# A change to a kernel

A Trainium2 kernel in raw Bass. Each change is traced through the code before it is run; then its result is given, and at the end why.

## The inputs

From the reference program:

~~~python
D_MODEL = 2048
BATCH = 1
SEQ = 256
DEPTH = 1
GLA_HEADS = 4
GLA_DK = 256
GLA_DV = 512
GLA_GATE_RANK = 16
GLA_GATE_TEMP = 16.0
GLA_CHUNK = 64
DSA_HEADS = 16
DSA_HEAD_DIM = 128
IDX_HEADS = 16
IDX_DIM = 64
DSA_TOPK = 256
DSA_QBLOCK = 128
MEM_LEN = 256
XATTN_HEADS = 4
XATTN_HEAD_DIM = D_MODEL // XATTN_HEADS
PEER_HEADS = 8
PEER_NKEYS = 128
PEER_NEXPERTS = PEER_NKEYS * PEER_NKEYS
PEER_KEY_DIM = 256
PEER_HALF = PEER_KEY_DIM // 2
PEER_TOPK = 16
PEER_BLOCK = 64
ROPE_THETA = 10000.0
RMS_EPS = 1e-6
IN_WIDTHS = (
    GLA_HEADS * GLA_DK,
    GLA_HEADS * GLA_DK,
    GLA_HEADS * GLA_DV,
    GLA_HEADS * GLA_DV,
    GLA_GATE_RANK,
    DSA_HEADS * DSA_HEAD_DIM,
    DSA_HEAD_DIM,
    DSA_HEAD_DIM,
    IDX_HEADS * IDX_DIM,
    IDX_DIM,
    IDX_HEADS,
    D_MODEL,
    D_MODEL,
)
IN_DIM = sum(IN_WIDTHS)
kernel_name = "hybrid_gla_dsa_peer_block"
_drawn_inputs = setup_inputs
def setup_inputs(seed: int = 0) -> dict:
    key = jax.random.key(seed)
    ks = jax.random.split(key, 24)
    f32 = jnp.float32
    D = D_MODEL
    L = DEPTH
    def nrm(k, shape, scale):
        return jax.random.normal(k, shape, f32) * scale
    def gain(k, shape):
        return 1.0 + 0.02 * jax.random.normal(k, shape, f32)
    return {
        "x": nrm(ks[0], (BATCH, SEQ, D), 1.0),
        "mem": nrm(ks[1], (BATCH, MEM_LEN, D), 1.0),
        "positions": jnp.broadcast_to(jnp.arange(SEQ, dtype=jnp.int32), (BATCH, SEQ)),
        "norm_mix_g": gain(ks[2], (L, D)),
        "w_in": nrm(ks[3], (L, D, IN_DIM), D ** -0.5),
        "gla_gate_w2": nrm(ks[4], (L, GLA_GATE_RANK, GLA_HEADS * GLA_DK), GLA_GATE_RANK ** -0.5),
        "gla_gate_b": nrm(ks[5], (L, GLA_HEADS * GLA_DK), 0.1),
        "gla_head_norm_g": gain(ks[6], (L, GLA_HEADS, GLA_DV)),
        "w_proj_gla": nrm(ks[7], (L, GLA_HEADS * GLA_DV, D), (GLA_HEADS * GLA_DV) ** -0.5),
        "w_proj_dsa": nrm(ks[8], (L, DSA_HEADS * DSA_HEAD_DIM, D), (DSA_HEADS * DSA_HEAD_DIM) ** -0.5),
        "w_out": nrm(ks[9], (L, D, D), D ** -0.5),
        "norm_x_g": gain(ks[10], (L, D)),
        "norm_mem_g": gain(ks[11], (L, D)),
        "w_xq": nrm(ks[12], (L, D, XATTN_HEADS * XATTN_HEAD_DIM), D ** -0.5),
        "w_xk": nrm(ks[13], (L, D, XATTN_HEADS * XATTN_HEAD_DIM), D ** -0.5),
        "w_xv": nrm(ks[14], (L, D, XATTN_HEADS * XATTN_HEAD_DIM), D ** -0.5),
        "w_xo": nrm(ks[15], (L, XATTN_HEADS * XATTN_HEAD_DIM, D), (XATTN_HEADS * XATTN_HEAD_DIM) ** -0.5),
        "norm_ffn_g": gain(ks[16], (L, D)),
        "peer_wq": nrm(ks[17], (L, D, PEER_HEADS * PEER_KEY_DIM), D ** -0.5),
        "peer_sub_keys": nrm(ks[18], (L, PEER_HEADS, 2, PEER_NKEYS, PEER_HALF), PEER_HALF ** -0.5),
        "peer_u": nrm(ks[19], (L, PEER_NEXPERTS, D), D ** -0.5),
        "peer_v": nrm(ks[20], (L, PEER_NEXPERTS, D), 0.5),
        "norm_final_g": gain(ks[21], (D,)),
    }
def setup_inputs(seed=0):
    import zlib
    import numpy as np
    out = dict(_drawn_inputs(seed))
    spreads = {}
    factors = {'gla_head_norm_g': 2.787,
     'norm_x_g': 4.819,
     'norm_mem_g': 3.886,
     'norm_final_g': 7.622,
     'norm_ffn_g': 5.867}
    for name, (base, spread) in spreads.items():
        noise = np.random.default_rng([zlib.crc32(name.encode()), seed]).standard_normal(out[name].shape)
        drawn = base * np.exp(spread * noise) if base else spread * noise
        out[name] = jnp.asarray(drawn.astype(out[name].dtype))
    for name, factor in factors.items():
        out[name] = (out[name] * factor).astype(out[name].dtype)
    return out
~~~

## The kernel

This version passes the check below. Parts that the changes do not touch are left out, as marked.

~~~python
from contextlib import ExitStack, contextmanager
import numpy as np
import concourse.bass as bass
from concourse import mybir
F32 = mybir.dt.float32
F32R = mybir.dt.float32r
I32 = mybir.dt.int32
U32 = mybir.dt.uint32
ALU = mybir.AluOpType
ACT = mybir.ActivationFunctionType
AX = mybir.AxisListType
P = 128
T = 256
TT = T // P
D = 2048
KT = D // P
CH = 256
UQ = 4
UK = KT // UQ
EPS = 1e-6
GLA_H, DK, DV, RANK = 4, 256, 512, 16
GATE_TEMP = 16.0
DSA_H, DH, IDX_H, IDX_D = 16, 128, 16, 64
TOPK = min(256, T // 4)
XH, XD = 4, D // 4
PEER_H, NKEYS, PTOP = 8, 128, 16
GROUPS = TT * PEER_H
RING = 8
BATCH = 4
VCOLS = D // 2
SPREAD = 16
COL = {}
_at = 0
for _name, _w in (("g_q", GLA_H * DK), ("g_k", GLA_H * DK), ("g_v", GLA_H * DV), ("g_r", GLA_H * DV), ("g_low", RANK),
                  ("d_q", DSA_H * DH), ("d_k", DH), ("d_v", DH), ("i_q", IDX_H * IDX_D), ("i_k", IDX_D), ("i_w", IDX_H),
                  ("gate_a", D), ("gate_b", D)):
    COL[_name] = _at
    _at += _w
IN_DIM = _at
IQ = 0
DQ = IQ + 2
GB = DQ + 4
GL = GB + 8
GA = GL + 12
XK = GA + 8
WO = XK + 4
XV = WO + 4
XQ = XV + 4
XO = XQ + 4
PQ = XO + 4
END = PQ + 4
LEVELS = (64, 32, 16, 8, 4, 2, 1)
C_IDENT = 0
C_MASK = P
C_COLS = C_MASK + P * len(LEVELS)
C_IOTA = C_COLS + 8
C_END = C_IOTA + NKEYS
INV_D, SGN_D, INV_I, SGN_I, EPSC = range(C_COLS, C_COLS + 5)
G_MIX, G_X, G_MEM, G_FFN, G_HEAD, G_BIAS, G_ROWS = 0, 16, 32, 48, 64, 80, 88
TWO_PI_1 = 6.28125
TWO_PI_2 = 0.00193500518798828125
TWO_PI_3 = 2 * np.pi - TWO_PI_1 - TWO_PI_2
ROUND = 1.5 * 2.0 ** 23
PI = 3.1415925
HIDDEN = -1.0e38
TAKEN = -3.0e38
NEG = -1.0e30
def constants():
    c = np.zeros((P, C_END), np.float32)
    c[:, C_IDENT:C_IDENT + P] = np.eye(P, dtype=np.float32)
    j, i = np.arange(P)[:, None], np.arange(P)[None, :]
    for n, m in enumerate(LEVELS):
        c[:, C_MASK + n * P:C_MASK + (n + 1) * P] = (j // (2 * m) == i // (2 * m)) & (j % (2 * m) < m) & (i % (2 * m) >= m)
# ... lines 74 to 79 left out
    c[:, C_IOTA:] = np.arange(NKEYS, dtype=np.float32)
    return c
class Chain:
    def __init__(self, eng, sem, apart):
        self.eng, self.sem, self.apart, self.base, self.n = eng, sem, apart, 0, 0
    def __call__(self, ins):
        ins.then_inc(self.sem, 1)
        self.n += 1
        self.apart(self.sem, self.base + self.n)
# ... lines 89 to 109 left out
def hybrid_block(nc, a):
    ctx = ExitStack()
    sems = {}
    def sem(name):
        if name not in sems:
            sems[name] = ctx.enter_context(nc.semaphore(name))
        return sems[name]
    base = (nc.sbuf_base + 63) // 64 * 64
    K = 1024
    def sb(name, shape, at, dt=F32):
        return nc.alloc_sbuf_tensor_at("b_" + name, [P] + list(shape), dt, offset=base + int(at))[:]
    RAW, HI, LO, ACTV, ATTN, HT, SCR, MRG, WRK, SML = (0, 32 * K, 48 * K, 64 * K, 96 * K, 128 * K, 144 * K, 160 * K,
# ... lines 122 to 177 left out
    sims = sb("sims", [GROUPS, 2, NKEYS], SCR)
    R = MRG + 4 * K
    sc = sb("sc", [2, NKEYS], R)
    sc2 = sb("sc2", [2, NKEYS], R + K)
    cand = sb("cand", [PTOP, PTOP], R + 2 * K)
    cand2 = sb("cand2", [PTOP, PTOP], R + 3 * K)
    u_ring = sb("u_ring", [RING, D], ACTV)
    spread = sb("spread", [T, NKEYS], RAW)
    row_hot = sb("row_hot", [RING, NKEYS], MRG)
    col_hot = sb("col_hot", [SPREAD, NKEYS], MRG + 8 * K)
    e_hi = sb("e_hi", [2, BATCH, T], MRG, F32R)
    e_lo = sb("e_lo", [2, BATCH, T], MRG + 8 * K, F32R)
    v_raw = sb("v_raw", [4, VCOLS], HT)
    v_hi = sb("v_hi", [2, VCOLS], SCR, F32R)
    v_lo = sb("v_lo", [2, VCOLS], SCR + 8 * K, F32R)
    gfin = sb("gfin", [D], HT)
    consts = sb("consts", [C_END], SML)
    s1 = SML + 4 * ((C_END + 7) // 8 * 8)
    ones = sb("ones", [T], s1)
    gains = sb("gains", [G_ROWS], s1 + K)
    g_low = sb("g_low", [T], s1 + K + 384)
    rstd = sb("rstd", [T], s1 + 2 * K + 384)
    masked = sb("masked", [TT, P], s1 + 3 * K + 384)
    sg = sb("sg", [2, 2, T], s1 + 4 * K + 384)
    gain_rows = sb("gain_rows", [P], s1 + 4 * K + 384)
    w2 = sb("w2", [GLA_H * DK], WRK + 11.5 * K)
    isel_all = sb("isel_all", [2, GROUPS * PTOP], s1 + 4 * K + 384)
    w_all = sb("w_all", [GROUPS * PTOP], s1 + 6 * K + 384)
    turned = sb("turned", [3, T], SML + 4 * C_MASK)
    onehot = sb("onehot", [PTOP, PTOP], s1)
    idx_all = sb("idx_all", [GROUPS * PTOP], s1 + K + 384, U32)
    gates_all = sb("gates_all", [GROUPS * PTOP], s1 + 2 * K + 384)
    s0 = s1 + 3 * K + 384
    tv = sb("tv", [2, PTOP], s0)
    ti = sb("ti", [2, PTOP], s0 + 128, U32)
    tif = sb("tif", [2, PTOP], s0 + 256)
    cv = sb("cv", [PTOP], s0 + 384)
    ci = sb("ci", [PTOP], s0 + 448, U32)
    cpart = sb("cpart", [2, PTOP], s0 + 512, U32)
    cpartf = sb("cpartf", [2, PTOP], s0 + 640)
    s2 = s1 + 8 * K + 384
    negmax = sb("negmax", [8], s2)
    psums = sb("psums", [8], s2 + 32)
    prec = sb("prec", [8], s2 + 64)
    gsum = sb("gsum", [8], s2 + 96)
    stat = sb("stat", [8], s2 + 128)
    egate = sb("egate", [PTOP], s2 + 160)
    dots = sb("dots", [PTOP], s2 + 224)
    gelu = sb("gelu", [PTOP], s2 + 288)
    stage_idx = sb("stage_idx", [4, PTOP], s2 + 416, U32)
    assert base + s2 + 672 <= nc.sbuf_usable_end
    ident = consts[:, C_IDENT:C_IDENT + P]
    def const(n):
        return consts[:, n:n + 1]
    def mask(n):
        return consts[:, C_MASK + n * P:C_MASK + (n + 1) * P]
    bank = [nc.alloc_psum_tensor(f"bank{n}", [P, 512], F32)[:] for n in range(8)]
    proj = [bank[c].rearrange("p (n t) -> p n t", n=2) for c in range(2)]
    w_landed = [sem(f"w_landed{s}") for s in range(2 * UQ)]
    w_high = sem("w_high")
    w_split = sem("w_split")
    units_used = sem("units_used")
    bank_free = [sem(f"bank_free{c}") for c in range(2)]
    def unit(p, c, q=0):
        return 8 * p + 4 * c + q
    def halves(x, m):
        return x.rearrange("p a (n s m) -> p (a n) s m", s=2, m=m)
    def load_pair(sp, apart, p, sources):
        for c, (w, col) in enumerate(sources):
            rows = w.rearrange("(q k p) n -> q p k n", q=UQ, p=P)
            for q in range(UQ):
                apart(w_split, unit(p, c, q) - 2 * UQ + 1)
                sp.dma_start(raw[:, UQ * c + q], rows[q][:, :, bass.ds(col, CH)]).then_inc(w_landed[UQ * c + q], 16)
    def split_high(act, p, c):
        for q in range(UQ):
            act.wait_ge(w_landed[UQ * c + q], p * 16 + 16)
            wait(act, units_used, unit(p, c, q) - UQ + 1)
            act.activation(w_hi[:, q], raw[:, UQ * c + q], ACT.Copy).then_inc(w_high, 1)
    def split_low(dve, p, c):
        for q in range(UQ):
            dve.wait_ge(w_high, unit(p, c, q) + 1)
            dve.tensor_tensor(w_lo[:, q], raw[:, UQ * c + q], w_hi[:, q].bitcast(F32), ALU.subtract).then_inc(w_split, 1)
    def multiply(pe, p, c, hi, lo, tokens_out=False):
        wait(pe, bank_free[c], p)
        for q in range(UQ):
            pe.wait_ge(w_split, unit(p, c, q) + 1)
            for n in range(2):
                for k in range(UK):
                    kt = UK * q + k
                    for t, (x, w) in enumerate(((hi, w_hi), (lo, w_hi), (hi, w_lo))):
                        if tokens_out:
                            lhs, rhs = x[:, kt, n * P:(n + 1) * P], w[:, q, k, :]
# ... lines 270 to 296 left out
    def squared(eng, tag, q):
# ... lines 298 to 300 left out
        elif q % 2:
# ... lines 302 to 342 left out
    TURNED = ("x", "mem")
    def turn_in(pe, tag, src, steps=range(8)):
        before = nth(TURNED, tag, 8)
        for j in steps:
            wait(pe, sem("copied_in"), before + j - 3 if j > 3 else 0)
# ... lines 348 to 352 left out
    def copy_in(act, tag, dst, steps=range(8)):
        before = nth(TURNED, tag, 8)
        for j in steps:
            act.wait_ge(sem("turned_in"), before + j + 1)
# ... lines 357 to 374 left out
    def _(sp):
        apart = Apart(sp, w_split)
        sp.dma_start(xN, a["x"][0].rearrange("(t p) d -> p t d", p=P)).then_inc(sem("x_landed"), 16)
        sp.wait_ge(sem("x_landed"), 16)
        for i in range(2):
            load_pair(sp, apart, IQ + i, [(w_in, COL["i_q"] + (2 * i + c) * CH) for c in range(2)])
        def stream(first, lo, hi, w, col=0):
            with sp.Fori(lo, hi) as i:
                load_pair(sp, apart, first + i, [(w, i * 2 * CH + col + c * CH) for c in range(2)])
        def gated(first, gate, w):
            with sp.Fori(0, 4) as i:
                load_pair(sp, apart, i * 2 + first, [(w_in, i * 2 * CH + COL[gate] + c * CH) for c in range(2)])
                load_pair(sp, apart, i * 2 + first + 1, [(w, i * 2 * CH + c * CH) for c in range(2)])
        stream(DQ, 0, 4, w_in, COL["d_q"])
        gated(GB, "gate_b", square("w_proj_dsa"))
        with sp.Fori(0, GLA_H) as h:
            load_pair(sp, apart, h * 3 + GL, [(w_in, h * DK + COL[n]) for n in ("g_q", "g_k")])
            load_pair(sp, apart, h * 3 + GL + 1, [(w_in, h * DV + COL["g_v"] + c * CH) for c in range(2)])
            load_pair(sp, apart, h * 3 + GL + 2, [(w_in, h * DV + COL["g_r"] + c * CH) for c in range(2)])
        gated(GA, "gate_a", square("w_proj_gla"))
        for first, name in ((XK, "w_xk"), (WO, "w_out"), (XV, "w_xv"), (XQ, "w_xq"), (XO, "w_xo"), (PQ, "peer_wq")):
            stream(first, 0, 4, square(name))
        sp.wait_ge(sem("dotted"), GROUPS * PTOP)
        v_rows = a["peer_v"][0]
        def load_values(b, first=False):
            for n in range(4 * BATCH):
                if not (first and n < 4):
                    apart(sem("v_split"), b * 4 * BATCH + (n - 3))
                rows = v_rows[bass.ds(b * 2 * BATCH * P + n // 2 * P, P)]
                sp.dma_start(v_raw[:, n % 4], rows[:, n % 2 * VCOLS:(n % 2 + 1) * VCOLS]).then_inc(v_landed[n % 4], 16)
        load_values(0, first=True)
        with sp.Fori(1, NKEYS // (2 * BATCH)) as b:
            load_values(b)
        sp.wait_ge(sem("v_split"), 2 * NKEYS - 2)
        sp.dma_start(gfin, a["norm_final_g"].partition_broadcast(P)).then_inc(sem("final_gain_landed"), 16)
        for t in range(TT):
            for n in range(4):
                sp.wait_ge(sem("out_ready"), 4 * t + n + 1)
                sp.dma_start(a["out"][0, t * P:(t + 1) * P, n * 512:(n + 1) * 512], hN[:, t, n * 512:(n + 1) * 512]
                             ).then_inc(sem("out_stored"), 16)
        sp.wait_ge(sem("out_stored"), 16 * TT * 4)
    @block.gpsimd
    def _(pool):
        apart = Apart(pool, sem("keep_ready"))
        def drop_hidden(out, in_, fill, done):
            pool.affine_select(out=out[:, 0:P], in_=in_[:, 0:P], compare_op=ALU.is_ge, fill=fill, base=0,
                               pattern=[[-1, P]], channel_multiplier=1)
            pool.affine_select(out=out[:, P:3 * P], in_=in_[:, P:3 * P], compare_op=ALU.is_ge, fill=fill, base=P,
                               pattern=[[-1, T]], channel_multiplier=1).then_inc(done, 1)
        pool.wait_ge(sem("idx_added"), IDX_H)
        drop_hidden(sel_work, score, HIDDEN, sem("hidden_dropped"))
        pool.wait_ge(sem("selected"), 1)
        drop_hidden(keep, score, 0.0, sem("keep_ready"))
        pool.wait_ge(sem("gla_operand"), GLA_H)
        pool.dma_start(memN, a["mem"][0].rearrange("(t p) d -> p t d", p=P)).then_inc(sem("mem_landed"), 16)
        pool.wait_ge(sem("cross_out"), XH)
        pool.dma_start(skN, a["peer_sub_keys"][0].rearrange("h s n d -> n (h s) d")).then_inc(sem("keys_landed"), 16)
        normed(pool, "h3")
        pool.wait_ge(sem("h_rows"), 8)
        for t in range(TT):
            pool.dma_start(xnN[:, t], a["norm_ffn_g"][0].partition_broadcast(P)).then_inc(sem("ffn_gain_landed"), 16)
        u_rows = a["peer_u"][0]
        def gather_rows(g, slot, early=False):
            pool.wait_ge(sem("routed"), g + 1)
            if not early:
                apart(sem("dotted"), g * PTOP + (1 - RING))
            pool.tensor_copy(stage_idx[:, slot], idx_all[:, bass.ds(g * PTOP, PTOP)]).then_inc(sem("idx_staged"), 1)
            apart(sem("idx_staged"), g + 1)
            for k in range(PTOP):
                if early and k == 0:
                    pool.wait_ge(units_used, unit(PQ, 0))
                if early and k == RING // 2:
                    pool.wait_ge(units_used, unit(END, 0))
                if not early or k >= RING:
                    apart(sem("dotted"), g * PTOP + (k - RING + 1))
                pool.indirect_dma_start(u_ring[:, k % RING], None, u_rows,
                                        bass.IndirectOffsetOnAxis(ap=stage_idx[:, slot, k:k + 1], axis=0)
                                        ).then_inc(u_landed[k % RING], 16)
# ... lines 453 to 463 stand in the diff
        with pool.Fori(1, 4) as i:
            for s in range(2):
                gather_rows(i * 2 + s, s)
        gather_rows(8, 0)
        mark_places(0)
        with pool.Fori(0, 3) as i:
            for s in range(2):
                gather_rows(i * 2 + (9 + s), 1 - s)
                mark_places(i * 2 + (1 + s))
        gather_rows(15, 1)
        mark_places(7)
        mark_places(8)
        with pool.Fori(9, GROUPS) as c:
            mark_places(c)
    @block.scalar
    def _(act):
        act.dma_start(consts, a["consts"]).then_inc(sem("consts_landed"), 16)
        for dst, src in ((gain_rows[G_MIX:G_X], a["norm_mix_g"][0].rearrange("(k p) -> k p", p=P)),
                         (gain_rows[G_X:G_MEM], a["norm_x_g"][0].rearrange("(k p) -> k p", p=P)),
                         (gain_rows[G_MEM:G_FFN], a["norm_mem_g"][0].rearrange("(k p) -> k p", p=P)),
                         (gain_rows[G_FFN:G_HEAD], a["norm_ffn_g"][0].rearrange("(k p) -> k p", p=P)),
                         (gain_rows[G_HEAD:G_BIAS], a["gla_head_norm_g"][0].rearrange("h (k p) -> (h k) p", p=P)),
                         (gain_rows[G_BIAS:G_ROWS], a["gla_gate_b"][0].rearrange("(k p) -> k p", p=P)),
                         (pos_i, a["positions"][0].partition_broadcast(P))):
            act.dma_start(dst, src).then_inc(sem("gains_landed"), 16)
        act.wait_ge(sem("x_landed"), 16)
        for dst, name, w in ((0, "i_k", IDX_D), (IDX_D, "i_k", IDX_D), (P, "d_k", DH), (2 * P, "d_v", DH), (3 * P, "i_w", IDX_H),
                             (3 * P + IDX_H, "g_low", RANK)):
            act.dma_start(small_w[:, :, dst:dst + w],
                          w_in[:, COL[name]:COL[name] + w].rearrange("(k p) n -> p k n", p=P)).then_inc(sem("small_landed"), 16)
        copy_in(act, "x", hT)
        act.wait_ge(sem("copied_in"), 8)
        squares(act, "x", hT, (0, 2))
        act.wait_ge(sem("gains_turned"), 1)
        act.activation(gains, bank[7][:, 0:G_ROWS], ACT.Copy).then_inc(sem("gains_ready"), 1)
        norm_root(act, "x")
        split_high(act, 0, 0)
        operand_high(act, "x", scr, act_hi)
        for n, tab in enumerate((sin_d, cos_d, sin_i, cos_i)):
            act.wait_ge(sem("angles"), n + 1)
            act.activation(tab, tab, ACT.Sin).then_inc(sem("tables"), 1)
        def swap_halves(src, w, done):
            for s in range(0, P, w):
                o = s ^ w
                ins = act.activation(swap[s:s + w, 0:src.shape[1]], src[o:o + w], ACT.Copy)
            ins.then_inc(done, 1)
        act.wait_ge(sem("small_done"), 5)
        operand_ready(act, "x")
        swap_halves(bank[2][:, 0:T].unsqueeze(1), IDX_D // 2, sem("small_swapped"))
        act.wait_ge(sem("small_roped"), 1)
        swap_halves(bank[3][:, 0:T].unsqueeze(1), DH // 2, sem("small_swapped"))
        act.activation(vdN, bank[4][:, 0:TT * DH].rearrange("p (t d) -> p t d", t=TT), ACT.Copy)
        act.activation(idx_w, bank[5][:, 0:TT * IDX_H].rearrange("p (t h) -> p t h", t=TT), ACT.Copy, scale=IDX_H ** -0.5)
        act.activation(g_low[0:RANK], bank[7][0:RANK, 0:T], ACT.Copy).then_inc(sem("small_copied"), 1)
        def index_relu(s):
            for h in range(4 * s, 4 * s + 4):
                act.wait_ge(sem("idx_scored"), h + 1)
# ... lines 521 to 537 left out
        def dsa_high(j):
            for hh in range(2):
                act.wait_ge(sem("dsa_out"), j * 2 + hh + 1)
                act.activation(att_hi[:, bass.ds(j * 2 + hh, 1)], bank[6 + hh][:, 0:T].unsqueeze(1), ACT.Copy
# ... lines 542 to 567 left out
        def gate_step(first, gate_evac=sigmoid_gate):
            def step(i):
                evacuating(act, split_high, i * 2 + first, gate_evac)
                evacuating(act, split_high, i * 2 + first + 1, nothing)
# ... lines 572 to 585 left out
        def gla_head(h):
# ... lines 587 to 622 left out
            act.activation(att_hi[:, bass.ds(h * 4, 4)], onorm, ACT.Copy).then_inc(sem("gla_high"), 1)
# ... lines 624 to 650 left out
        def run(first, lo, hi, evac):
            over(act, lo, hi, lambda i: evacuating(act, split_high, i + first, evac))
        def keys_at(i, c):
            return kcT[:, bass.ds(i * 4 + 2 * c, 2)]
        def values_at(i, c):
            return vcN[:, :, bass.ds(i * 2 * CH + c * CH, CH)]
# ... lines 657 to 683 left out
        for h in range(XH):
            def evac(p, c, h=h):
# ... lines 686 to 693 left out
                elif h >= 1:
# ... lines 695 to 721 left out
        def peer_pair(p, i, last=False):
# ... lines 723 to 727 left out
            for c in range(2):
                act.wait_ge(sem("peer_scored"), i * 2 + c + 1)
                view = bank[2 + c].rearrange("p (s t n) -> p s t n", s=2, t=TT)
                for t in range(TT):
                    dst = sims[:, bass.ds(i * 2 + (t * PEER_H + c), 1)].rearrange("p g s n -> p (g s) n")
# ... lines 733 to 738 left out
        def spread_out(c):
            for m in range(SPREAD // 4):
                act.wait_ge(sem("token_spread"), c * SPREAD + 4 * m + 4)
                act.activation(spread[:, bass.ds(c * SPREAD + 4 * m, 4)], bank[m % 2].rearrange("p (t i) -> p t i", t=4),
                               ACT.Copy).then_inc(sem("spread_copied"), 1)
        def turned_tables(t):
            act.wait_ge(sem("tables_in_bank"), t + 1)
            act.activation(turned[:, :, t * P:(t + 1) * P], bank[0][:, 0:3 * P].rearrange("p (n t) -> p n t", n=3), ACT.Copy
# ... lines 747 to 751 left out
        def split_weights_high(b, slot):
            act.activation(e_hi[:, slot], spread[:, :, bass.ds(b * BATCH, BATCH)].rearrange("p t i -> p i t"), ACT.Copy
                           ).then_inc(sem("e_high"), 1)
        def values_high(b, first=False, last=False):
            for n in range(4 * BATCH):
                act.wait_ge(v_landed[n % 4], b * 64 + (n // 4 + 1) * 16)
                if not (first and n < 2):
                    act.wait_ge(sem("v_used"), b * 4 * BATCH + (n - 1))
                act.activation(v_hi[:, n % 2], v_raw[:, n % 4], ACT.Copy).then_inc(sem("v_high"), 1)
                if n % (2 * BATCH) == 3 and not (last and n > 4):
                    par = n // (2 * BATCH)
                    if not (first and par == 0):
# ... lines 764 to 792 left out
        values_high(0, first=True)
        with act.Fori(1, NKEYS // (2 * BATCH) - 1) as b:
            values_high(b)
        values_high(NKEYS // (2 * BATCH) - 1, last=True)
        for n in (0, 1, 4, 5, 2, 3, 6):
            act.wait_ge(sem("v_used"), 2 * NKEYS - 1 + n % 4 // 2)
# ... lines 799 to 803 left out
    def _(pe):
# ... lines 805 to 888 left out
        def gated(first, lo, hi):
            def step(i):
                for c in range(2):
                    multiply(pe, i * 2 + first, c, act_hi, act_lo)
                for c in range(2):
                    project(i * 2 + first + 1, c)
# ... lines 895 to 957 left out
        def run(first, lo, hi, hi_op, lo_op, tokens_out=False):
            def step(i):
                for c in range(2):
                    multiply(pe, i + first, c, hi_op, lo_op, tokens_out)
# ... lines 962 to 1006 left out
        pe.wait_ge(sem("cross_operand"), XH)
        run(XO, 0, 2, act_hi, act_lo)
        pe.wait_ge(sem("keys_landed"), 16)
        for g in range(2 * PEER_H):
            mm = pe.transpose(bank[2 + g // 4][:, (g % 4) * P:(g % 4 + 1) * P], skN[:, g], ident)
            if g % 4 == 3:
                mm.then_inc(sem("keys_turned"), 1)
        run(XO, 2, 4, act_hi, act_lo)
        pe.wait_ge(bank_free[1], PQ)
        pe.wait_ge(sem("keys_ready"), 4)
        def turn_rows(steps):
            for j in steps:
                if j >= 4:
                    pe.wait_ge(sem("h_rows"), j - 3)
                t = j // 4
                for k in range(4):
                    mm = pe.transpose(bank[2 + j % 4][:, k * P:(k + 1) * P], hT[:, (j % 4) * 4 + k, t * P:(t + 1) * P], ident)
                mm.then_inc(sem("rows_turned"), 1)
        turn_rows(range(4))
        norm_sums(pe, "h3")
        turn_rows(range(4, 8))
        operand_ready(pe, "h3")
        def peer_pair(i):
            for c in range(2):
                multiply(pe, i + PQ, c, att_hi, att_lo)
            for c in range(2):
                pe.wait_ge(bank_free[c], i + PQ + 1)
                wait(pe, sem("sims_ready"), i * 2 + c - 1)
                for s in range(2):
                    for t in range(TT):
                        o = (s * TT + t) * NKEYS
                        mm = pe.matmul(bank[2 + c][:, o:o + NKEYS], qp[:, c, s, t * P:(t + 1) * P],
                                       skT[:, bass.ds(i * 4 + 2 * c + s, 1)].rearrange("p g n -> p (g n)"), start=True, stop=True)
                mm.then_inc(sem("peer_scored"), 1)
        peer_pair(0)
        with pe.Fori(1, 4) as i:
            peer_pair(i)
        def turn_tables(t):
            pe.wait_ge(sem("weights_ready"), (t + 1) * PEER_H)
            wait(pe, sem("spread_copied"), t * P // 4)
            for n, src in enumerate((isel_all[:, 0], isel_all[:, 1], w_all)):
                mm = pe.transpose(bank[0][:, n * P:(n + 1) * P], src[:, t * P:(t + 1) * P], ident)
            mm.then_inc(sem("tables_in_bank"), 1)
            pe.wait_ge(sem("tables_turned"), t + 1)
        def spread_weights(c, first=False):
# ... lines 1052 to 1058 stand in the diff
        def seed(banks):
            for n in banks:
                pe.matmul(bank[n], ident, hN[:, n // 4, n % 4 * 512:(n % 4 + 1) * 512], start=True, stop=False,
                          skip_group_check=True)
        def values(b, last=False):
            for n in range(4 * BATCH):
                if n % (2 * BATCH) == 0:
                    pe.wait_ge(sem("e_split"), b * 2 + (n // (2 * BATCH) + 1))
                pe.wait_ge(sem("v_split"), b * 4 * BATCH + n + 1)
                slot, i, v = n // (2 * BATCH), n // 2 % BATCH, n % 2
                for t in range(TT):
                    for e, x in ((e_hi, v_hi), (e_lo, v_hi), (e_hi, v_lo)):
                        for m in range(2):
                            mm = pe.matmul(bank[4 * t + 2 * v + m], e[:, slot, i, t * P:(t + 1) * P],
                                           x[:, v, m * 512:(m + 1) * 512], start=False,
                                           stop=(last and n >= 4 * BATCH - 2 and x is v_lo), skip_group_check=True)
                mm.then_inc(sem("v_used"), 1)
        pe.wait_ge(sem("sims_ready"), PEER_H)
        seed(range(2, 8))
        turn_tables(0)
        spread_weights(0, first=True)
        with pe.Fori(1, 8) as c:
            spread_weights(c)
        turn_tables(1)
        with pe.Fori(8, GROUPS) as c:
            spread_weights(c)
        pe.wait_ge(sem("spread_copied"), T // 4)
        seed(range(2))
        with pe.Fori(0, NKEYS // (2 * BATCH) - 1) as b:
            values(b)
        values(NKEYS // (2 * BATCH) - 1, last=True)
    @block.vector
    def _(dve):
        link = Chain(dve, sem("vector_step"), Apart(dve, sem("ones_ready")))
        dve.memset(ones, 1.0).then_inc(sem("ones_ready"), 1)
        dve.wait_ge(sem("copied_in"), 8)
        squares(dve, "x", hT, (1, 3), on_activation=False)
        dve.wait_ge(sem("gains_ready"), 1)
        norm_scale(dve, link, "x", hT, G_MIX)
        operand_low(dve, "x", scr, act_hi, act_lo)
        split_low(dve, 0, 0)
        dve.wait_ge(sem("gains_landed"), 16 * 7)
        link(dve.tensor_copy(pos_f, pos_i))
        for inv, sin_t, cos_t in ((INV_D, sin_d, cos_d), (INV_I, sin_i, cos_i)):
            link(dve.tensor_scalar(angle, pos_f, const(inv), None, ALU.mult))
            for tab, shift in ((sin_t, 0.0), (cos_t, 0.25)):
                link(dve.tensor_scalar(turns, angle, 1.0 / (2 * np.pi), shift, ALU.mult, ALU.add))
                link(dve.tensor_scalar(turns, turns, ROUND, None, ALU.add))
                link(dve.tensor_scalar(turns, turns, ROUND, None, ALU.subtract))
                link(dve.scalar_tensor_tensor(out=tab, in0=turns, scalar=-TWO_PI_1, in1=angle, op0=ALU.mult, op1=ALU.add))
                link(dve.scalar_tensor_tensor(out=tab, in0=turns, scalar=-TWO_PI_2, in1=tab, op0=ALU.mult, op1=ALU.add))
                link(dve.scalar_tensor_tensor(out=tab, in0=turns, scalar=-TWO_PI_3, in1=tab, op0=ALU.mult, op1=ALU.add))
                link(dve.tensor_scalar(tab, tab, shift * 2 * np.pi, PI, ALU.add, ALU.min))
                dve.tensor_scalar(tab, tab, -PI, None, ALU.max).then_inc(sem("angles"), 1)
        dve.wait_ge(sem("tables"), 4)
        for tab, sgn in ((sin_d, SGN_D), (sin_i, SGN_I)):
            link(dve.tensor_scalar(tab, tab, const(sgn), None, ALU.mult))
        def rope(src, n, cos_t, sin_t, out, done, bank_done=None):
            wide = [P, n, T]
            ins = dve.tensor_tensor(rot[:, 0:n], src, cos_t.unsqueeze(1).broadcast_to(wide), ALU.mult)
            if bank_done is not None:
                ins.then_inc(bank_done, 1)
            link(dve.tensor_tensor(swap[:, 0:n], swap[:, 0:n], sin_t.unsqueeze(1).broadcast_to(wide), ALU.mult))
            dve.tensor_tensor(out, rot[:, 0:n], swap[:, 0:n], ALU.add).then_inc(done, 1)
        dve.wait_ge(sem("small_swapped"), 1)
        rope(bank[2][:, 0:T].unsqueeze(1), 1, cos_i, sin_i, kiT.unsqueeze(1), sem("small_roped"))
        dve.wait_ge(sem("small_swapped"), 2)
        rope(bank[3][:, 0:T].unsqueeze(1), 1, cos_d, sin_d, kdT.unsqueeze(1), sem("small_roped"))
        def index_add(s):
# ... lines 1128 to 1170 left out
        def dsa_low(j):
            for hh in range(2):
                dve.wait_ge(sem("dsa_high"), j * 2 + hh + 1)
                o = bass.ds(j * 2 + hh, 1)
                dve.tensor_tensor(att_lo[:, o], bank[6 + hh][:, 0:T].unsqueeze(1), att_hi[:, o].bitcast(F32), ALU.subtract
# ... lines 1176 to 1195 left out
        def branch_b(i):
            def merge_b(p, c):
                multiplied(dve, p, c)
                dve.tensor_tensor(merged[:, bass.ds(i * 4 + 2 * c, 2)], proj[c], sg[:, c], ALU.mult).then_inc(bank_free[c], 1)
# ... lines 1200 to 1228 left out
        def gla_head(h):
            def level_diff(lev):
                m = P >> lev
                blocks = "p a (n m) -> p (a n) m"
                c = cum[:, bass.ds(h * 2, 2)].rearrange(blocks, m=2 * m)
                dve.tensor_tensor(decay[lev % 2].rearrange(blocks, m=2 * m), c, c[:, :, m - 1:m].broadcast_to([P, T // m, 2 * m]),
# ... lines 1235 to 1247 left out
            def levels_added(lo, hi):
                for lev in range(lo, hi):
# ... lines 1250 to 1254 left out
                    m = (mask(lev - 1) if lev < 8 else ident).unsqueeze(1).broadcast_to([P, 2, P])
# ... lines 1256 to 1281 left out
            for e in range(4):
                ins = dve.scalar_tensor_tensor(out=onorm[:, e], in0=bank[6 + e // 2][:, (e % 2) * T:(e % 2 + 1) * T],
                                               scalar=gains[:, bass.ds(h * 4 + G_HEAD + e, 1)], in1=rstd, op0=ALU.mult,
# ... lines 1285 to 1289 left out
            o = bass.ds(h * 4, 4)
# ... lines 1291 to 1294 left out
        def branch_a(i):
            def merge_a(p, c):
                multiplied(dve, p, c)
                link(dve.tensor_tensor(sg[:, c], proj[c], sg[:, c], ALU.mult))
                m = merged[:, bass.ds(i * 4 + 2 * c, 2)]
# ... lines 1300 to 1310 left out
        def run(first, lo, hi, evac=None):
            def step(i):
                def add_residual(p, c):
                    multiplied(dve, p, c)
                    r = hT[:, bass.ds(i * 4 + 2 * c, 2)]
                    dve.tensor_tensor(r, r, proj[c], ALU.add).then_inc(bank_free[c], 1)
                evacuating(dve, split_low, i + first, evac or add_residual)
# ... lines 1318 to 1367 left out
                                           op0=ALU.mult, op1=ALU.mult)
        link(ins)
        def top16(values, indices, src, rest):
            link(dve.max(values[:, 0:8], src))
            link(dve.max_index(indices[:, 0:8], values[:, 0:8], src))
            link(dve.match_replace(rest, values[:, 0:8], src, TAKEN))
            link(dve.max(values[:, 8:16], rest))
            link(dve.max_index(indices[:, 8:16], values[:, 8:16], rest))
        wide = [P, PTOP, PTOP]
        def route(g):
            at = bass.ds(g * PTOP, PTOP)
            link(dve.tensor_copy(sc, sims[:, bass.ds(g, 1)].rearrange("p g s n -> p (g s) n")))
            for s in range(2):
                top16(tv[:, s], ti[:, s], sc[:, s], sc2[:, s])
            link(dve.tensor_copy(tif, ti))
            link(dve.tensor_tensor(cand, tv[:, 0].unsqueeze(2).broadcast_to(wide), tv[:, 1].unsqueeze(1).broadcast_to(wide),
                                   ALU.add))
            wait(dve, sem("gate_exped"), g)
            top16(cv, ci, cand.rearrange("p a b -> p (a b)"), cand2.rearrange("p a b -> p (a b)"))
            dve.tensor_scalar(stat[:, 4:5], cv[:, 0:1], -1.0, None, ALU.mult).then_inc(sem("cands_ready"), 1)
            link(dve.tensor_scalar(cpart[:, 0], ci, 4, None, ALU.logical_shift_right))
            link(dve.tensor_scalar(cpart[:, 1], ci, PTOP - 1, None, ALU.bitwise_and))
            link(dve.tensor_copy(cpartf, cpart))
            for s in range(2):
                iota = consts[:, C_IOTA:C_IOTA + PTOP].unsqueeze(1).broadcast_to(wide)
                link(dve.tensor_tensor(onehot, cpartf[:, s].unsqueeze(2).broadcast_to(wide), iota, ALU.is_equal))
                link(dve.tensor_tensor(onehot, onehot, tif[:, s].unsqueeze(1).broadcast_to(wide), ALU.mult))
                link(dve.tensor_reduce(isel_all[:, s, at], onehot, AX.X, ALU.add))
            dve.scalar_tensor_tensor(out=idx_all[:, at], in0=isel_all[:, 0, at], scalar=float(NKEYS), in1=isel_all[:, 1, at],
                                     op0=ALU.mult, op1=ALU.add).then_inc(sem("routed"), 1)
            dve.wait_ge(sem("gate_exped"), g + 1)
            link(dve.reciprocal(stat[:, 5:6], stat[:, 5:6]))
            link(dve.tensor_scalar(gates_all[:, at], egate, stat[:, 5:6], None, ALU.mult))
        def dot_rows(g, t):
            for k in range(PTOP):
                dve.wait_ge(u_landed[k % RING], g * 32 + (k // RING + 1) * 16)
                u = u_ring[:, k % RING]
                dve.tensor_tensor_reduce(u, u, xnN[:, t], 1.0, 0.0, ALU.mult, ALU.add, dots[:, k:k + 1]
                                         ).then_inc(sem("dotted"), 1)
        def weigh(g):
            at = bass.ds(g * PTOP, PTOP)
            dve.wait_ge(sem("gelu_ready"), g + 1)
            dve.tensor_tensor(w_all[:, at], gelu, gates_all[:, at], ALU.mult).then_inc(sem("weights_ready"), 1)
        def mark_rows(c):
            if isinstance(c, int) and c % PEER_H == 0:
                dve.wait_ge(sem("tables_turned"), c // PEER_H + 1)
            for k in range(SPREAD):
                if not isinstance(c, int) or c > 0 or k >= RING:
                    dve.wait_ge(sem("token_spread"), c * SPREAD + (k + 1 - RING))
                token = bass.ds(c * SPREAD + k, 1)
                dve.tensor_scalar(row_hot[:, k % RING], consts[:, C_IOTA:], turned[:, 0, token], turned[:, 2, token],
                                  ALU.is_equal, ALU.mult).then_inc(sem("rows_ready"), 1)
        def split_weights_low(b, slot):
            dve.wait_ge(sem("e_high"), b + 1)
            dve.tensor_tensor(e_lo[:, slot], spread[:, :, bass.ds(b * BATCH, BATCH)].rearrange("p t i -> p i t"),
                              e_hi[:, slot].bitcast(F32), ALU.subtract).then_inc(sem("e_split"), 1)
        def values_low(b, last=False):
            for n in range(4 * BATCH):
                dve.wait_ge(sem("v_high"), b * 4 * BATCH + n + 1)
                dve.tensor_tensor(v_lo[:, n % 2], v_raw[:, n % 4], v_hi[:, n % 2].bitcast(F32), ALU.subtract
                                  ).then_inc(sem("v_split"), 1)
                if n % (2 * BATCH) == 3 and not (last and n > 4):
                    par = n // (2 * BATCH)
                    split_weights_low(b * 2 + (par + 1), 1 - par)
        run(PQ, 0, 2, nothing)
        dve.wait_ge(sem("sims_ready"), 1)
        route(0)
        run(PQ, 2, 3, nothing)
        dve.wait_ge(sem("sims_ready"), 2)
        route(1)
        evacuating(dve, split_low, PQ + 3, nothing, last=True)
        dve.wait_ge(sem("sims_ready"), PEER_H)
        dot_rows(0, 0)
        route(2)
        weigh(0)
        with link.loop(1, 8, ROUTE_PER) as g:
            dot_rows(g, 0)
            route(g + 2)
            weigh(g)
        dot_rows(8, 1)
        route(10)
        weigh(8)
        mark_rows(0)
        with link.loop(9, 14, ROUTE_PER) as g:
            dot_rows(g, 1)
            route(g + 2)
            weigh(g)
            mark_rows(g - 8)
        for g in (14, 15):
            dot_rows(g, 1)
            weigh(g)
            mark_rows(g - 8)
        mark_rows(8)
        with dve.Fori(9, GROUPS) as c:
            mark_rows(c)
        split_weights_low(0, 0)
        with dve.Fori(0, NKEYS // (2 * BATCH) - 1) as b:
            values_low(b)
        values_low(NKEYS // (2 * BATCH) - 1, last=True)
        dve.wait_ge(sem("v_used"), 2 * NKEYS)
        link(dve.tensor_copy(hN[:, 1, 3 * 512:], bank[7]))
        link(dve.tensor_tensor_reduce(hN[:, 1, 3 * 512:], hN[:, 1, 3 * 512:], hN[:, 1, 3 * 512:], 1.0, 0.0, ALU.mult, ALU.add,
                                      gsum[:, 7:8]))
        dve.wait_ge(sem("out_squares"), 1)
        dve.tensor_reduce(stat[:, 6:8], gsum.rearrange("p (t n) -> p t n", t=TT), AX.X, ALU.add).then_inc(sem("out_summed"), 1)
        dve.wait_ge(sem("out_root"), 1)
        link(dve.reciprocal(stat[:, 0:2], stat[:, 6:8]))
        dve.wait_ge(sem("final_gain_landed"), 16)
        for t in range(TT):
            for n in range(4):
                c = slice(n * 512, (n + 1) * 512)
                dve.scalar_tensor_tensor(out=hN[:, t, c], in0=bank[4 * t + n], scalar=stat[:, t:t + 1], in1=gfin[:, c],
                                         op0=ALU.mult, op1=ALU.mult).then_inc(sem("out_ready"), 1)
    ctx.close()
DSA_PER = 14
GLA_PER = 8
ROUTE_PER = 29
_INS = ['x', 'mem', 'positions', 'norm_mix_g', 'w_in', 'gla_gate_w2', 'gla_gate_b', 'gla_head_norm_g', 'w_proj_gla',
        'w_proj_dsa', 'w_out', 'norm_x_g', 'norm_mem_g', 'w_xq', 'w_xk', 'w_xv', 'w_xo', 'norm_ffn_g', 'peer_wq',
        'peer_sub_keys', 'peer_u', 'peer_v', 'norm_final_g']
def kernel(**inputs):
    import concourse.bacc as bacc
    from concourse.bass_utils import run_bass_kernel_spmd
    nc = bacc.Bacc("TRN2", target_bir_lowering=False, num_devices=1)
    arrays = {f"in_{n}": np.ascontiguousarray(inputs[n]) for n in _INS}
    arrays["in_consts"] = constants()
    args = {n[3:]: nc.dram_tensor(n, v.shape, mybir.dt.from_np(v.dtype), kind="ExternalInput").ap() for n, v in arrays.items()}
    args["out"] = nc.dram_tensor("out_0", (1, T, D), F32, kind="ExternalOutput").ap()
    hybrid_block(nc, args)
    r = run_bass_kernel_spmd(nc, [arrays], core_ids=[0])
    return r.results[0]["out_0"]
~~~

## The check

Each version is built for the chip and then run in the instruction-level simulator with its race detector on. The run must end, and the outputs must be finite and agree with the reference within bounds. A version can fail by a data race, a semaphore race, a deadlock, NaN or inf, wrong values, a read of memory that it has not written, or a refusal by the build. The simulator fills memory that was never written with NaN and refuses most reads of bytes that still belong to an earlier tile. The race detector takes semaphore waits and drains, with what follows from them, as order. Queue order serves between TensorE's matmuls and transposes, except in the row-tile case below; on another engine it does not order a compute instruction's write after an earlier compute instruction's read, whatever the distance. It also counts as data races, when nothing orders them, two engines on one PSUM bank and 32-partition quadrant, reads included; two matmuls from different row tiles of one tiling mode into one bank and quadrant; and two Pool instructions in which different Q7 cores both read or both write the same 16 partitions, the cores being counted from each operand's start partition. A wait on an engine's compute instruction covers its earlier compute instructions. Most reads of SBUF or PSUM bytes last written under another tensor's name are refused, padding included.

## Change 1, to the kernel above

~~~diff
--- before.py
+++ after.py
@@ -453,11 +453,13 @@
         def mark_places(c):
             if isinstance(c, int) and c % PEER_H == 0:
                 pool.wait_ge(sem("tables_turned"), c // PEER_H + 1)
-            for k in range(SPREAD):
+            for k in range(0, SPREAD, 4):
                 if not isinstance(c, int) or c > 0:
-                    pool.wait_ge(sem("token_spread"), c * SPREAD + (k + 1 - SPREAD))
-                pool.tensor_scalar(col_hot[:, k], consts[:, C_IOTA:], turned[:, 1, bass.ds(c * SPREAD + k, 1)], None,
-                                   ALU.is_equal).then_inc(sem("places_ready"), 1)
+                    pool.wait_ge(sem("token_spread"), c * SPREAD + (k + 4 - SPREAD))
+                wide = [P, 4, NKEYS]
+                pool.tensor_tensor(col_hot[:, k:k + 4], consts[:, C_IOTA:].unsqueeze(1).broadcast_to(wide),
+                                   turned[:, 1, bass.ds(c * SPREAD + k, 4)].unsqueeze(2).broadcast_to(wide), ALU.is_equal
+                                   ).then_inc(sem("places_ready"), 1)
         gather_rows(0, 0, early=True)
         pool.wait_ge(sem("sims_ready"), PEER_H)
         gather_rows(1, 1)
@@ -1052,7 +1054,7 @@
             for k in range(SPREAD):
                 if k % 4 == 0 and not (first and k < 8):
                     pe.wait_ge(sem("spread_copied"), c * (SPREAD // 4) + (k // 4 - 1))
-                pe.wait_ge(sem("places_ready"), c * SPREAD + k + 1)
+                pe.wait_ge(sem("places_ready"), c * (SPREAD // 4) + k // 4 + 1)
                 pe.wait_ge(sem("rows_ready"), c * SPREAD + k + 1)
                 pe.matmul(bank[k // 4 % 2][:, k % 4 * P:(k % 4 + 1) * P], col_hot[:, k], row_hot[:, k % RING], start=True,
                           stop=True).then_inc(sem("token_spread"), 1)
~~~

### Trace

1. Hunk 1, `mark_places` (Pool): the loop becomes `range(0, SPREAD, 4)`. The `token_spread` wait offset becomes `k + 4 - SPREAD`. One `tensor_tensor` writes `col_hot[:, k:k + 4]` from the iota in `consts` and four columns of `turned[:, 1]`, and `places_ready` rises once per four slots. Hunk 2, `spread_weights` (PE): the wait becomes `c * (SPREAD // 4) + k // 4 + 1`.

2. Count of `places_ready`. Chunk c raises it four times, so it stands at 4c on entry.
   - At c=0, k=0..3, PE waits for 1, the first group, slots 0..3. At k=4 it waits for 2, and at k=15 for 4.
   - At c=7, k=9 it waits for 28+2+1=31, the group k=8..11 of chunk 7.
   - At c=15, k=15 it waits for 64, the final total over 16 chunks.

   Pool calls `mark_places` for 0, then 1..6 from `i * 2 + (1 + s)`, then 7, 8 and 9..15. That is each chunk once and in order. Old counts of 16 per chunk survive in no printed line. The new counts agree.

3. Can Pool overwrite a slot PE still reads? Group k of chunk c replaces slots k..k+3, last read by tokens 16(c-1)+k..16(c-1)+k+3. The increment of the last of these makes `token_spread` 16(c-1)+k+4.
   - The new wait is `c * SPREAD + (k + 4 - SPREAD)`. At c=1, k=0 it is 4; at c=1, k=12 it is 16; at c=15, k=12 it is 240.
   - Each equals the count needed, and a wait on a matmul covers earlier matmuls.

   Keeping the old `k + 1` would have freed three slots early; `k + 4` closes the question.

4. Does the coarser wait make a cycle? For chunk 1, group 12 waits for 16 tokens. PE needs groups of chunk 0 only, written with no `token_spread` wait, and `rows_ready` 16 from `mark_rows(0)`, which stands before the DVE loop.
   - DVE `mark_rows(1)` at g=9 needs `token_spread` 9 at k=0, supplied by chunk 0, and 24 at k=15. The latter needs PE through chunk 1's eighth token, hence groups 0 and 4 of chunk 1, which wait for 4 and 8.
   - Pool's `gather_rows(9, 1)` precedes `mark_places(1)` and needs dots that DVE makes before `mark_rows(1)`.
   - The largest wait inside a chunk was 16c before and is 16c now, so later gathers are not held for a later token.

   The `spread_copied` waits depend on ACT evacuating finished groups of four tokens, not on Pool running ahead. No cycle appears.

5. Reads of `turned`. Chunk 7 reads columns 112..127 and chunk 8 reads 128..143; four-wide groups start at multiples of four and never cross 128. `mark_places(0)` waits for `tables_turned` 1, and `mark_places(8)` for 2. ACT writes the half 128..255 for t=1, and chunk 7 reads the other half; the bytes are disjoint. `turned` occupies 3*256*4=3072 bytes from `C_MASK`, below the 3584 bytes of masks, so the iota beyond `C_COLS` is intact. The wider read therefore adds no unfilled column.

6. Shapes and values. `consts[:, C_IOTA:]` is [128,128], unsqueezed to [128,1,128] and broadcast to [128,4,128]. The four places go [128,4] to [128,4,1] to the same shape. The output is [128,4,128]. Element (p,j,n) compares iota n with the place of token 16c+k+j, as the former scalar comparison did. Both inputs are F32, and zero-step source dims also appear in DVE's `onehot` instructions.

7. Legality on Pool. All operands are SBUF, so the PSUM prohibition does not apply, and all start at partition 0. Thus each Q7 core stays on its own 16 partitions, and successive Pool instructions do not cross cores. The Trainium skill's GPSIMD page describes `TENSOR_TENSOR` on Pool with two SBUF inputs. For `is_equal` in that form on Pool the Trainium skill does not say; the comparison was formerly a Pool `tensor_scalar`. This stays an open build risk. Sharing the port with DVE costs time only.

8. Reuse of `col_hot` bytes. `e_lo` starts at `MRG + 8 * K` too. Its first DVE write follows ACT's `e_high`; the lines ordering ACT after `spread_copied` are left out, but the last spread follows every matmul, and each matmul waits for its Pool group. The change leaves that chain's end in place.

9. The riskiest new access is the four-slot write of `col_hot`, closed by `pool.wait_ge(sem("token_spread"), c * SPREAD + (k + 4 - SPREAD))`. No fault was found in counts, shapes or order; the remaining doubt is a build refusal of the Pool comparison. The forecast is a pass.

Verdict before the run: it passes the check (chance of passing: 80 in 100).

### Result

The version was refused by the build.

~~~text
AssertionError: tensor_tensor on nc.gpsimd: is_equal with in0 dt.float32, in1 dt.float32 and out dt.float32 has no Pool-engine datapath: with a floating-point out the Pool engine runs only pow, or add, subtract and mult on floating-point inputs (neuron-cc: NCC_IBIR766 "the Pool engine only supports pow/add/subtract/mult for float TensorTensor", or NCC_IXCG966 / NCC_IXCG083 when in0 is a 32- or 64-bit integer); use nc.vector.tensor_tensor
  line 1498, in kernel: hybrid_block(nc, args)
  line 416, in hybrid_block: @block.gpsimd
  line 470, in _: mark_places(0)
  line 460, in mark_places: pool.tensor_tensor(col_hot[:, k:k + 4], consts[:, C_IOTA:].unsqueeze(1).broadcast_to(wide),
~~~

## Trying a fix

Step 7 found this fault as its open build risk: `ALU.is_equal` in a Pool `tensor_tensor`. The message names in0, in1 and out as float32, for which Pool runs only pow, add, subtract and mult. Line 460, reached from `mark_places(0)`, is that instruction. The comparison must become a wide subtract and a compare with a constant.

~~~diff
--- before.py
+++ after.py
@@ -459,6 +459,9 @@
                 wide = [P, 4, NKEYS]
                 pool.tensor_tensor(col_hot[:, k:k + 4], consts[:, C_IOTA:].unsqueeze(1).broadcast_to(wide),
-                                   turned[:, 1, bass.ds(c * SPREAD + k, 4)].unsqueeze(2).broadcast_to(wide), ALU.is_equal
-                                   ).then_inc(sem("places_ready"), 1)
+                                   turned[:, 1, bass.ds(c * SPREAD + k, 4)].unsqueeze(2).broadcast_to(wide), ALU.subtract
+                                   ).then_inc(sem("places_offset"), 1)
+                apart(sem("places_offset"), c * (SPREAD // 4) + (k // 4 + 1))
+                pool.tensor_scalar(col_hot[:, k:k + 4], col_hot[:, k:k + 4], 0.0, None,
+                                   ALU.is_equal).then_inc(sem("places_ready"), 1)
         gather_rows(0, 0, early=True)
         pool.wait_ge(sem("sims_ready"), PEER_H)
~~~

The subtract is a permitted float operation, and `is_equal` returns to a Pool `tensor_scalar`. Iota and place are small integers, so their difference is zero exactly where they match. The wait on `places_offset`, 1 for the first group and 64 for the last, orders the read after the write. `places_ready` still rises once per group. New risks are one more semaphore, the left-out body of `Apart`, and the immediate compare over four slots; a pass is likely. Chance of passing: 86 in 100.

The patched version passed the check.

The run confirms that the build accepts the subtract and the four-slot compare and that the added wait orders them; nothing was run on a chip. The patch cures the fault and gives up one Pool instruction per four slots, using two and a wait. "The comparison must become a wide subtract" is too strong: four `tensor_scalar` compares per group keep the grouped counts too. The body of `Apart` is left out, so its use rested on the printed calls.

## Why change 1 failed

The rule that decides the case comes from the build: whether Pool has a datapath depends on the instruction form, the operation and the dtypes together. Before the change, the comparison stood in `pool.tensor_scalar(..., None, ALU.is_equal)`, a form that the build accepts on float32. That form protected these lines, and the swap to `tensor_tensor` removed it while leaving the operation and the dtype alone.

On a chip. The build refuses this version, so no program exists and nothing reaches a chip.

The trace in hindsight. Step 7 went wrong. It had the deciding question in hand and left it as "an open build risk", yet the forecast was a pass at 80. The step set the former Pool `tensor_scalar` beside the new form, but acceptance of the one is no evidence for the other, and neither is the skill page's add in `TENSOR_TENSOR` form on Pool.

The printed code gave a warning: its other `tensor_tensor` with `ALU.is_equal`, the `onehot` line in `route`, is on `dve`, while Pool's `is_equal` was a `tensor_scalar`. Step 6 used that DVE line to support zero-step operands, without noting that it says nothing of the operation on Pool. Step 9 then named the four-slot write as the riskiest access and closed it by a semaphore wait, which cannot settle whether the instruction exists.

The recounts in steps 2 and 3 hold, and the patched version keeps their counts.

To carry over. When a change swaps a Pool `tensor_scalar` for a `tensor_tensor`, check the operation against what Pool runs in that form and dtype: with float32 throughout, `is_equal` is refused, and an accepted `tensor_scalar` comparison is no evidence for it.
